# A change to a kernel

A Trainium2 kernel in raw Bass. Each change is traced through the code before it is run; then its result is given, and at the end why.

## The inputs

From the reference program:

~~~python
D_MODEL = 1024
BATCH = 1
SEQ = 512
DEPTH = 2
DEC_BATCH = 8
DEC_SEQ = 16
PAST_LEN = 256
CHUNK = 64
Q_BLOCK = 128
N_A = DEPTH // 2
N_B = DEPTH - N_A
SB_HEADS = 16
SB_HEAD_DIM = D_MODEL // SB_HEADS
SB_WIDTH = SB_HEADS * SB_HEAD_DIM
DA_HEADS = 8
DA_HEAD_DIM = D_MODEL // (2 * DA_HEADS)
DA_V_DIM = 2 * DA_HEAD_DIM
DA_WIDTH = DA_HEADS * DA_V_DIM
DA_QK_WIDTH = DA_HEADS * 2 * DA_HEAD_DIM
ROT_DIM = DA_HEAD_DIM // 4
ROPE_THETA = 500000.0
NORM_EPS = 1e-6
MASK_VALUE = -1e30
kernel_name = "yoco_stickbreak_diffattn_stream_step"
_drawn_inputs = setup_inputs
def setup_inputs(seed: int = 0) -> dict:
    key = jax.random.key(seed)
    ks = jax.random.split(key, 32)
    f32 = jnp.float32
    D = D_MODEL
    sd = D ** -0.5
    def nrm(k, shape, s=1.0):
        return jax.random.normal(k, shape, f32) * s
    def gain(k, shape):
        return 1.0 + 0.05 * jax.random.normal(k, shape, f32)
    return {
        "x_prompt": nrm(ks[0], (BATCH, SEQ, D)),
        "x_sample": nrm(ks[1], (DEC_BATCH, DEC_SEQ, D)),
        "c_prompt": nrm(ks[2], (BATCH, D)),
        "c_sample": nrm(ks[3], (DEC_BATCH, D)),
        "cache_a_k": nrm(ks[4], (N_A, DEC_BATCH, PAST_LEN, SB_HEADS, SB_HEAD_DIM)),
        "cache_a_v": nrm(ks[5], (N_A, DEC_BATCH, PAST_LEN, SB_HEADS, SB_HEAD_DIM)),
        "cache_b_k": nrm(ks[6], (DEC_BATCH, PAST_LEN, DA_HEADS, 2, DA_HEAD_DIM)),
        "cache_b_v": nrm(ks[7], (DEC_BATCH, PAST_LEN, DA_HEADS, DA_V_DIM)),
        "ln_pre_a": gain(ks[8], (N_A, D)),
        "ln_post_a": gain(ks[9], (N_A, D)),
        "mod_w_a": nrm(ks[10], (N_A, D, 3 * D), sd),
        "mod_b_a": nrm(ks[11], (N_A, 3 * D), 0.02),
        "w_in_a": nrm(ks[12], (N_A, D, 4 * SB_WIDTH), sd),
        "w_out_a": nrm(ks[13], (N_A, SB_WIDTH, D), SB_WIDTH ** -0.5),
        "ln_kv": gain(ks[14], (D,)),
        "mod_w_kv": nrm(ks[15], (D, 2 * D), sd),
        "mod_b_kv": nrm(ks[16], (2 * D,), 0.02),
        "w_kv_b": nrm(ks[17], (D, DA_QK_WIDTH + DA_WIDTH), sd),
        "ln_pre_b": gain(ks[18], (N_B, D)),
        "ln_post_b": gain(ks[19], (N_B, D)),
        "mod_w_b": nrm(ks[20], (N_B, D, 3 * D), sd),
        "mod_b_b": nrm(ks[21], (N_B, 3 * D), 0.02),
        "w_in_b": nrm(ks[22], (N_B, D, DA_QK_WIDTH + DA_WIDTH), sd),
        "w_out_b": nrm(ks[23], (N_B, DA_WIDTH, D), DA_WIDTH ** -0.5),
        "lambda_q1": nrm(ks[24], (N_B, DA_HEAD_DIM), 0.1),
        "lambda_k1": nrm(ks[25], (N_B, DA_HEAD_DIM), 0.1),
        "lambda_q2": nrm(ks[26], (N_B, DA_HEAD_DIM), 0.1),
        "lambda_k2": nrm(ks[27], (N_B, DA_HEAD_DIM), 0.1),
        "subln_b": gain(ks[28], (N_B, DA_V_DIM)),
    }
def setup_inputs(seed=0):
    import zlib
    import numpy as np
    out = dict(_drawn_inputs(seed))
    spreads = {}
    factors = {'mod_b_kv': 2.701, 'lambda_q1': 5.746, 'lambda_k1': 8.0}
    for name, (base, spread) in spreads.items():
        noise = np.random.default_rng([zlib.crc32(name.encode()), seed]).standard_normal(out[name].shape)
        drawn = base * np.exp(spread * noise) if base else spread * noise
        out[name] = __import__('jax').numpy.asarray(drawn.astype(out[name].dtype))
    for name, factor in factors.items():
        out[name] = (out[name] * factor).astype(out[name].dtype)
    return out
~~~

## The kernel

This version passes the check below. Parts that the changes do not touch are left out, as marked.

~~~python
import math
from contextlib import ExitStack
import numpy as np
import concourse.bass as bass
from concourse import mybir
from concourse.alu_op_type import AluOpType as ALU
F32 = mybir.dt.float32
BF16 = mybir.dt.bfloat16
F32R = mybir.dt.float32r
ACT = mybir.ActivationFunctionType
AX = mybir.AxisListType
P = 128
D = 1024
KT = D // P
SEQ = 512
NT = SEQ // P
NSEQ = 8
NEW = 16
TT = NT + 1
TOK = TT * P
PAST = 256
PK = PAST // P
KEYS = PAST + NEW
PAIRS = 8
HD = 64
NC = 512
ROWS = 1 + NSEQ
# ... lines 28 to 30 left out
ROT = HD // 4
HALF = ROT // 2
LAMBDA_INIT = 0.8 - 0.6 * math.exp(-0.3)
HEAD = 8
UNITS = [(h, i) for i in (3, 2, 1, 0) for h in (0, 1)]
KB = 256
C_ID, C_SEL, C_EXP, C_EXS, C_COS, C_SIN, C_M0, C_M1 = 0, 128, 137, 265, 393, 433, 473, 474
C_PAIR = 475
C_N = C_PAIR + 2 * P
# ... lines 40 to 50 left out
        pos = (P * i + p) if i < NT else PAST + p % NEW
# ... lines 52 to 65 left out
def build(nc, i, o):
    ctx = ExitStack()
    with ctx:
# ... lines 69 to 78 left out
        X, RA, RB, RC, RD, KN = (region(20) for _ in range(6))
        WR, RH = region(16), region(5)
# ... lines 81 to 84 left out
        def sub(r, a, n):
            return r[:, int(a * KB):int(a * KB) + n]
# ... lines 87 to 94 left out
        mraw = [cut(WR, 8 + 4 * b, k=2, n=NC) for b in range(2)]
        G = [sb(f"gate_{l}", [P, 2, D]) for l in "ab"]
        modT = sb("modT", [P, 6, KT, ROWS])
        const = sb("const", [P, C_N])
        ident = const[:, C_ID:C_ID + P]
        maskf = cut(WR, 12, n=3 * P + NEW)
        maskb = sb("maskb", [P, 2 * P + NEW + P], BF16)
# ... lines 102 to 112 left out
        subs = sb("subs", [P, 1])
        first = [cut(r, 0, k=KT, n=NC) for r in (RA, RB, RC, RD)]
# ... lines 115 to 122 stand in the diff
        kbT, qbT, vb, kbn, qbn, obuf = feat(RA), feat(RB), tok(RD), tok(KN), tok(X), tok(X)
        ysb = tok(KN)
        junk = [sub(RH, 2 * b, NC) for b in range(2)]
        qz = cut(WR, 8, b=2, h=2, n=NC)
# ... lines 127 to 134 left out
        qb = cut(X, 17, k=PAIRS, n=32)
# ... lines 136 to 144 left out
        gate0 = G[0][:, :, :].rearrange("p a n -> p (a n)")
        spr, cmat, osb = cut(gate0, 0, g=2, n=KEYS), cut(gate0, 3, g=2, n=P), cut(gate0, 4, b=2, n=2 * P)
        sq = cut(gate0, 0, b=2, n=D)
        ps = [ctx.enter_context(nc.psum_tensor(f"bank{b}", [P, NC], F32)) for b in range(8)]
# ... lines 149 to 179 left out
        SL = 4
        A0, YA, B0, YB = 0, 6, 8, 14
        dst_of = {"ak": knat, "av": v, "aq": qnat, "bk": kbn, "bv": vb, "bq": qbn}
        freed, count = {}, {"act": 0, "dve": 0}
        for ci, (kind, _, _) in enumerate(chunks):
            for t in range(TT):
                engines = ("act", "dve") if kind[0] == "y" else (("act", "dve")[t % 2],)
# ... lines 187 to 190 left out
        mods = [("a", i["mod_w_a"][0], c) for c in range(6)] + [("kv", i["mod_w_kv"], c) for c in range(4)] \
            + [("b", i["mod_w_b"][0], c) for c in range(6)]
        order = [0, 1, 2, 3, 4, 5, 14, 15, 6, 7, 8, 9, 10, 11, 12, 13]
        tasks, task_end = [], []
# ... lines 195 to 200 stand in the diff
        s_maskb, s_silu_c, s_cz, s_lam, s_lamx, s_sub = (sem(n) for n in (
# ... lines 202 to 204 left out
        s_whi, s_wlo, s_wu = sem("w_high"), sem("w_low"), sem("w_slot_used")
        s_mu, s_macc, s_msum, s_mout, s_mdone = (sem(n) for n in (
            "mod_slot_used", "mod_first_summed", "mod_partial_read", "mod_out", "mod_read"))
        s_dve = sem("dve_chain")
        s_ss, s_var, s_sqrt, s_xh = sem("squares_summed"), sem("variance"), sem("sqrt_done"), sem("normed_ready")
        s_tr, s_trA, s_trV = sem("transposed"), sem("transposed_read_act"), sem("transposed_read_dve")
        s_pj, s_pjA, s_pjV = sem("projected"), sem("projected_read_act"), sem("projected_read_dve")
        s_hhi, s_hlo = sem("h_high"), sem("h_low")
        s_stored = {n: sem("stored_" + n) for n in ("ak", "av", "bk", "bv")}
        s_rot = sem("rotated")
        s_yv, s_ysr, s_x2, s_xr, s_xs = (sem(n) for n in (
            "y_variance", "y_sqrt", "x_updated", "x_back", "x_spilled"))
        s_gact, s_gate = sem("gate_silu"), sem("gated")
        s_zero = sem("zeroed")
        s_gw = [[sem(f"g_weights_in{l}{b}") for b in range(2)] for l in "ab"]
        s_ghi, s_glo, s_g, s_gr = ([sem(f"g_{n}_{l}") for l in "ab"] for n in ("w_high", "w_low", "projected", "read"))
        a_qz, a_vst, a_z, a_sig, a_ex, a_mul, a_t, a_at, a_av, a_or = (sem("a_" + n) for n in (
            "q_staged", "v_staged", "z_ready", "sigmoids", "scanned", "a_ready", "t_ready", "at_ready", "o_ready", "o_read"))
        c_kt, c_krA, c_krV, c_q, c_z, c_sig, c_ex, c_mul, c_t, c_at, c_av, c_or = (sem("c_" + n) for n in (
            "k_transposed", "k_read_act", "k_read_dve", "q_staged", "z_ready", "sigmoids", "scanned",
            "a_ready", "t_ready", "at_ready", "o_ready", "o_read"))
# ... lines 226 to 234 left out
        s_osq, s_oss, s_ov, s_osr, s_og, s_oin, s_out = (sem(n) for n in (
            "o_squares", "o_sums", "o_var", "o_sqrt", "o_scaled", "o_sample_in", "y_stored"))
        def wait_slot_used(eng, n):
            ci, s = divmod(n, SL)
            if s == SL - 1:
                eng.wait_ge(s_pj, TT * (ci + 1))
            else:
                eng.wait_ge(s_wu, (SL - 1) * ci + s + 1)
        def wait_read(eng, ci, t):
            for e, v_ in freed[ci, t]:
                eng.wait_ge({"act": s_pjA, "dve": s_pjV}[e], v_)
# ... lines 246 to 292 stand in the diff
            sp.dma_start(cin, i["cT"]).then_inc(s_c, 16)
            sp.dma_start(const[:, :], i["consts"]).then_inc(s_const, 16)
            sp.dma_start(first[0], i["mod_w_a"][0].rearrange("(k p) n -> p k n", p=P)[:, :, 0:NC]).then_inc(s_first[0], 16)
# ... lines 296 to 404 left out
        def _(pool):
# ... lines 406 to 408 left out
            def zero(a):
                zeros[0] += 1
                nc.gpsimd.memset(a, 0.0).then_inc(s_zero, 1)
                pool.wait_ge(s_zero, zeros[0])
# ... lines 413 to 422 left out
            def stage_new(s, b, kt_src, q_src, kt_dst, q_dst, done, z_done):
                pool.wait_ge(z_done, s * 2 + HEAD)
                new = bass.ds(s * NEW + SEQ, NEW)
                copies = [(kt_dst[b][:, :, PAST:KEYS], kt_src[:, :, new]), (q_dst[0:HD, :, 0:NEW], q_src[0:HD, :, new]),
                          (q_dst[HD:P, :, NEW:32], q_src[HD:P, :, new])]
                for n, (dst, src) in enumerate(copies):
                    nc.gpsimd.tensor_copy(dst, src).then_inc(done, 1)
# ... lines 430 to 442 stand in the diff
                    stage_q(p, b, qT, a_qz, a_z, 8)
# ... lines 444 to 447 left out
            zero(qb)
# ... lines 449 to 463 stand in the diff
            pool.wait_ge(b_or, HEAD + NT * PAIRS)
            zero(qbb)
            zero(swT[:, :, P:WTW])
# ... lines 467 to 470 left out
        def _(act):
# ... lines 472 to 486 left out
            def w_high(n):
                if n >= SL * len(chunks):
                    return
                act.wait_ge(s_w[n % 2], 16 * (n // 2 + 1))
                if n >= 2:
                    wait_slot_used(act, n - 2)
                nc.scalar.activation(whl[:, n % 2, 0, :], wraw[n % 2], ACT.Copy).then_inc(s_whi, 1)
            def h_high(name, k):
                split_ready(act, name, k)
                nc.scalar.activation(hhi[:, k, :], h_src[name][:, k, :], ACT.Copy).then_inc(s_hhi, 1)
            def read(ci):
                kind, c = chunks[ci][0], chunks[ci][2]
                for t in range(TT):
                    for e, v_ in freed[ci, t]:
# ... lines 501 to 506 left out
                                                 accum_out=ysq[:, c, t:t + 1]).then_inc(s_pjA, 1)
# ... lines 508 to 544 stand in the diff
                nc.scalar.activation(whl[:, b, 0, :], wraw[b], ACT.Copy).then_inc(s_ghi[l], 1)
# ... lines 546 to 552 stand in the diff
                w = P * (UNITS[u][1] + 1)
# ... lines 554 to 616 left out
            for k in range(KT):
                nc.scalar.activation(gT[:, k, :], gT[:, k, :], ACT.Silu).then_inc(s_gact, 1)
# ... lines 619 to 621 left out
            stream(YA, B0)
            def y_root(layer):
                act.wait_ge(s_yv, layer + 1)
                nc.scalar.activation(yvar[:, 2, :], yvar[:, 1, :], ACT.Sqrt).then_inc(s_ysr, 1)
# ... lines 626 to 643 stand in the diff
                act.wait_ge(b_t, p * NT + (HEAD + u - 1))
# ... lines 645 to 726 left out
        def _(dve):
# ... lines 728 to 735 left out
            nc.vector.memset(cT[:, :, ROWS:32], 0.0).then_inc(s_cz, 1)
            def norm(stage, dst):
                a, b = TT * stage, TT * (stage + 1)
                dve.wait_ge(s_ss, b)
                nc.vector.tensor_scalar(ss[:, a:b], ss[:, a:b], 1.0 / D, EPS, ALU.mult, ALU.add).then_inc(s_var, 1)
                dve.wait_ge(s_sqrt, stage + 1)
                link(nc.vector.reciprocal(rstd[:, a:b], ss[:, a:b]))
# ... lines 743 to 756 stand in the diff
                dve.wait_ge(s_mout, n + 1)
                if c < 4:
                    vi = {"a": 0, "kv": 2, "b": 4}[group] + c // 2
# ... lines 760 to 766 stand in the diff
                        link(nc.vector.tensor_tensor(dst, src, bias, ALU.add))
                        ln = lnT[:, vi // 2, k].unsqueeze(2).to_broadcast([P, 4, ROWS])
                        link(nc.vector.tensor_scalar(dst, dst, 1.0, None, ALU.add))
                        nc.vector.tensor_tensor(dst, dst, ln, ALU.mult).then_inc(s_mdone, 1)
# ... lines 771 to 777 left out
            def w_low(n):
                if n >= SL * len(chunks):
                    return
                dve.wait_ge(s_whi, n + 1)
                nc.vector.tensor_tensor(whl[:, n % 2, 1, :], wraw[n % 2], whl[:, n % 2, 0, :].bitcast(F32), ALU.subtract)\
                    .then_inc(s_wlo, 1)
            def h_low(name, k):
                dve.wait_ge(s_hhi, H_BASE[name] + k + 1)
                nc.vector.tensor_tensor(hlo[:, k, :], h_src[name][:, k, :], hhi[:, k, :].bitcast(F32), ALU.subtract)\
                    .then_inc(s_hlo, 1)
            def read(ci):
                kind, c = chunks[ci][0], chunks[ci][2]
                for t in range(TT):
                    for e, v_ in freed[ci, t]:
# ... lines 792 to 794 left out
                        if kind[0] == "y":
                            dst = ysb[:, t, NC * c:NC * (c + 1)]
                            dve.wait_ge(s_pjA, freed[ci, t][0][1])
                        else:
                            dst = dst_of[kind][:, t, NC * (c % 2):NC * (c % 2 + 1)]
                        if kind[0] == "y":
                            gate = G[int(ci >= YB)][:, int(t == NT), NC * c:NC * (c + 1)]
# ... lines 802 to 826 stand in the diff
            dve.wait_ge(s_lamx, 1)
# ... lines 828 to 836 left out
            norm(0, xh)
# ... lines 838 to 887 stand in the diff
                nc.vector.tensor_tensor(whl[:, b, 1, :], wraw[b], whl[:, b, 0, :].bitcast(F32), ALU.subtract)\
                    .then_inc(s_glo[l], 1)
            def scan(p, u):
# ... lines 891 to 893 left out
                st = stay[:, u % 4, w - 1:0:-1]
# ... lines 895 to 973 left out
            def residual(layer):
                dve.wait_ge(s_pjA, freed[(YA, YB)[layer] + 1, TT - 1][0][1])
                link(nc.vector.tensor_tensor(yvar[:, 0, :], ysq[:, 0, :], ysq[:, 1, :], ALU.add))
                nc.vector.tensor_scalar(yvar[:, 1, :], yvar[:, 0, :], 1.0 / D, EPS, ALU.mult, ALU.add).then_inc(s_yv, 1)
# ... lines 978 to 980 left out
                dve.wait_ge(s_pjV, freed[(YA, YB)[layer] + 1, TT - 1][1][1])
                for t in range(TT):
# ... lines 983 to 1006 stand in the diff
# ... lines 1007 to 1068 left out
            for t in range(TT):
                dve.wait_ge(s_osq, t + 1)
                nc.vector.tensor_reduce(small[:, 8 * t:8 * t + 8], sq[:, t % 2, :].rearrange("p (h e) -> p h e", h=PAIRS),
                                        AX.X, ALU.add).then_inc(s_oss, 1)
            dve.wait_ge(s_oss, TT)
# ... lines 1074 to 1087 stand in the diff
            stream(YB, len(chunks))
            residual(1)
        @block.tensor
        def _(pe):
            for s in (a_z, a_t, a_av, c_kt, c_z, c_t, c_av, b_s, b_t, b_o, d_kt, d_s, d_wt, d_o, *s_g):
                pe.sem_inc(s, HEAD)
            mm, tp = nc.tensor.matmul, nc.tensor.transpose
            def parts(out, a, w, start, stop):
                (ah, al), (wh, wl) = a, w
                mm(out, ah, wh, start=start, stop=False)
                mm(out, ah, wl, start=False, stop=False)
# ... lines 1099 to 1115 stand in the diff
                if n >= 2:
# ... lines 1117 to 1150 stand in the diff
                    pe.wait_ge(s_wlo, n + 1)
# ... lines 1152 to 1157 stand in the diff
                                wait_read(pe, ci - 1, t)
                            tt = slice(P * t, P * (t + 1))
                            last = parts(ps[t][:, :], (hhi[:, k, tt], hlo[:, k, tt]), (w[0][:, kk, :], w[1][:, kk, :]),
                                         k == 0, k == KT - 1)
                            if k == KT - 1:
                                last.then_inc(s_pj, 1)
                    if s < SL - 1:
                        last.then_inc(s_wu, 1)
                    if ci < YA:
# ... lines 1167 to 1187 stand in the diff
                    pe.wait_ge(s_glo[l], p + (HEAD + 1))
                if kq == 0:
                    pe.wait_ge(s_gr[l], p * 2 + (HEAD + half))
                w = [whl[:, b, a, :].rearrange("p (k n) -> p k n", k=KT) for a in range(2)]
                for k in (2 * kq, 2 * kq + 1):
                    tt = slice(320 * half, 320 * (half + 1))
                    last = parts(ps[7][:, 0:320], (w[0][:, k, :], w[1][:, k, :]), (hhi[:, k, tt], hlo[:, k, tt]),
                                 k == 0, k == KT - 1)
                if kq == 3:
# ... lines 1197 to 1203 stand in the diff
                w = P * (q + 1)
# ... lines 1205 to 1208 left out
                mm(ps[u % 4][:, P * q:w], identb, mask_sb, start=False, stop=True, skip_group_check=True).then_inc(a_z, 1)
# ... lines 1210 to 1298 left out
            pe.wait_ge(c_krA, HEAD + 2 * NSEQ)
# ... lines 1300 to 1314 stand in the diff
                w = P * (q + 1)
# ... lines 1316 to 1318 left out
                for c in range(2):
                    mm(ps[2 * (u % 2) + c][:, 0:w], qz[:, b, c, P * q:P * (q + 1)], kbT[:, p, 0:w], start=True, stop=True)
                    last = mm(ps[2 * (u % 2) + c][:, P * q:w], identb, mask_da, start=False, stop=True, skip_group_check=True)
# ... lines 1322 to 1386 left out
                    sample_b(it * 2 + b, b, True)
# ... lines 1388 to 1395 stand in the diff
         ("bk_p", (1, SEQ, 8, 2, HD)), ("bv_p", (1, SEQ, 8, P)), ("ak_s", (1, NSEQ, NEW, 16, HD)),
         ("av_s", (1, NSEQ, NEW, 16, HD)), ("bk_s", (NSEQ, NEW, 8, 2, HD)), ("bv_s", (NSEQ, NEW, 8, P))]
# ... lines 1398 to 1421 left out
~~~

## The check

Each version is built for the chip and then run in the instruction-level simulator with its race detector on. The run must end, and the outputs must be finite and agree with the reference within bounds. A version can fail by a data race, a semaphore race, a deadlock, NaN or inf, wrong values, a read of memory that it has not written, or a refusal by the build. The simulator fills memory that was never written with NaN and refuses most reads of bytes that still belong to an earlier tile.

## Change 1, to the kernel above

~~~diff
--- before.py
+++ after.py
@@ -115,8 +115,8 @@
         cT, cin = cut(RH, 0, k=KT, r=32), cut(RH, 1, k=KT, r=ROWS)
         lamv = cut(RH, 1.5, a=4, d=HD)
         gvec = [[sub(X, 8 * l + 4 * b, D) for b in range(2)] for l in range(2)]
-        def msum(pos):
-            return sub(RH, 3, NC) if pos % 2 == 0 else sub(RC, 16, NC) if pos < 4 else sub(X, 16, NC)
+        def msum(m):
+            return sub(RH, 3, NC) if m % 2 == 0 else sub(RC, 16, NC) if m < 4 else sub(X, 16, NC)
         xh, h32a = tok(KN), feat(RB)
         kT, qT, gT, v, knat, qnat = feat(RA), feat(RB), feat(RC), tok(RD), tok(KN), tok(RC)
         xh2, hkv32, hb32 = tok(RC), feat(RD), feat(RB)
@@ -195,6 +195,10 @@
         for pos, m in enumerate(order):
             tasks += [(pos, r) for r in range(1 if mods[m][2] < 4 else 2)]
             task_end.append(len(tasks))
+        def sum_of(pos):
+            return pos if pos < 4 else 4 + (pos - 4) // 2
+        def mod_bank(n):
+            return ps[7] if n >= 4 else ps[2 + n % 2]
         def tasks_of(ci):
             return [n for n, (pos, _) in enumerate(tasks) if 0 <= ci < 6 and pos in (4 + 2 * ci, 5 + 2 * ci)]
         s_const, s_mask, s_x, s_c, s_vec = sem("const_in"), sem("mask_in"), sem("x_in"), sem("c_in"), sem("vectors_in")
@@ -246,47 +250,65 @@
         def wait_chunk_read(eng, ci):
             for t in (TT - 2, TT - 1):
                 wait_read(eng, ci, t)
-        STAGES = ("xa", "ka", "qa", "xb", "kb", "qb", "og")
-        GROUPS = [("s", 0), ("s", 1)] + [("p", k) for k in range(KT)]
+        ALL = [("s", 0), ("s", 1)] + [("p", k) for k in range(KT)]
+        HALVES = [[("s", j)] + [("p", 4 * j + k) for k in range(4)] for j in range(2)]
+        STAGES = [("xa", ALL, (6, 7)), ("ka", ALL, (6,)), ("q1a", HALVES[0], (6,)), ("q2a", HALVES[1], (0, 1, 2, 3)),
+                  ("xb", ALL, (5, 6, 7)), ("kb", ALL, (5, 6, 7)), ("q1b", HALVES[0], (5, 6, 7)), ("q2b", HALVES[1], (0, 1, 2, 3)),
+                  ("og", ALL[2:] + ALL[:2], (5, 6, 7))]
         tr_of, uses = {}, []
-        for st in STAGES:
+        for st, groups, banks in STAGES:
             tr_of[st] = []
-            for g, (kind, k) in enumerate(GROUPS):
+            for g, grp in enumerate(groups):
                 affine = st in ("xa", "xb")
-                engines = ["dve"] if (affine and kind == "s") or st == "og" else ["act", "dve"] if st == "xb" \
+                engines = ["dve"] if (affine and grp[0] == "s") or st == "og" else ["act", "dve"] if st == "xb" \
                     else [("act", "dve")[g % 2]]
-                tr_of[st].append((len(uses), engines))
-                uses.append(engines)
+                tr_of[st].append((len(uses), grp))
+                uses.append((engines, banks[g % len(banks)]))
         def tr_done(n, e):
-            return sum(e in u for u in uses[:n + 1])
+            return sum(e in u for u, _ in uses[:n + 1])
         def wait_tr_read(eng, n):
-            for e in uses[n]:
+            for e in uses[n][0]:
                 eng.wait_ge({"act": s_trA, "dve": s_trV}[e], tr_done(n, e))
+        def wait_group_read(eng, st, grp):
+            wait_tr_read(eng, next(n for n, g in tr_of[st] if g == grp))
         def wait_stage_read(eng, st):
             n = tr_of[st][-1][0]
             for e, s_ in (("act", s_trA), ("dve", s_trV)):
                 if tr_done(n, e):
                     eng.wait_ge(s_, tr_done(n, e))
-        def tr_dst(dst, g):
-            kind, k = GROUPS[g]
+        def tr_dst(dst, grp):
+            kind, k = grp
             return dst[:, k, 0:SEQ] if kind == "p" else dst[:, 4 * k:4 * k + 4, SEQ:TOK]
-        def tr_bank(n, g):
-            b = ps[n % 4]
-            return b[:, :] if GROUPS[g][0] == "p" else b[:, :].rearrange("p (a n) -> p a n", a=4)
+        def tr_bank(n, grp):
+            b = ps[uses[n][1]]
+            return b[:, :] if grp[0] == "p" else b[:, :].rearrange("p (a n) -> p a n", a=4)
+        beside = {}
+        for k, idx in ((0, 5), (0, 6), (1, 7), (1, 8), (2, 9)):
+            beside.setdefault((A0, k), []).append(("xa", idx))
+            beside.setdefault((B0, k), []).append(("xb", idx))
+        for idx in range(len(ALL)):
+            beside.setdefault((A0 + 2, idx + 1) if idx < 7 else (A0 + 3, idx - 6), []).append(("ka", idx))
+            beside.setdefault((YB - 2, idx // 2), []).append(("kb", idx))
+        for idx in range(len(HALVES[0])):
+            beside.setdefault((YA - 1, idx + 1), []).append(("q1a", idx))
+            beside.setdefault((YB - 1, idx + 3), []).append(("q1b", idx))
         H_BASE = {"xa": 0, "ya": KT, "kv": 2 * KT, "b": 3 * KT, "yb": 4 * KT}
         h_src = {"xa": h32a, "ya": feat(RB), "kv": hkv32, "b": hb32, "yb": gT}
         def split_ready(eng, name, k):
             if name in ("xa", "kv"):
                 st = "xa" if name == "xa" else "xb"
-                wait_tr_read(eng, tr_of[st][2 + k][0])
-                wait_tr_read(eng, tr_of[st][k // 4][0])
+                wait_group_read(eng, st, ("p", k))
+                wait_group_read(eng, st, ("s", k // 4))
             elif name == "ya":
                 eng.wait_ge(s_gate, k + 1)
             elif name == "b":
                 wait_slot_used(eng, SL * 11 + k // 2)
             else:
-                wait_tr_read(eng, tr_of["og"][2 + k][0])
-                wait_tr_read(eng, tr_of["og"][k // 4][0])
+                wait_group_read(eng, "og", ("p", k))
+                wait_group_read(eng, "og", ("s", k // 4))
+        tr_out = {"ka": kT, "q1a": qT, "kb": kbT, "q1b": qbT}
+        def beside_slot(n):
+            return [g for k in (2 * (n % SL), 2 * (n % SL) + 1) for g in beside.get((n // SL, k), []) if g[0] in tr_out]
         block = ctx.enter_context(nc.Block())
         @block.sync
         def _(sp):
@@ -430,13 +452,12 @@
                     pool.wait_ge(done, s * 3 + (HEAD + n + 1))
             store("ak", knat, 1)
             store("av", v, 3)
-            wait_chunk_read(pool, 5)
-            wait_stage_read(pool, "qa")
-            pool.wait_ge(s_mdone, len(tasks))
-            pool.wait_ge(s_stored["ak"], 32)
+            pool.wait_ge(s_mu, SL * YA)
             for b in range(2):
                 zero(qz[HD:P, b, 0, :])
                 zero(qz[0:HD, b, 1, :])
+            wait_stage_read(pool, "q2a")
+            pool.wait_ge(s_stored["ak"], 32)
             with pool.Fori(0, PAIRS // 2) as it:
                 for b in range(2):
                     p = it * 2 + b
@@ -449,15 +470,15 @@
             with pool.Fori(0, NSEQ // 2) as it:
                 for b in range(2):
                     stage_new(it * 2 + b, b, kT, qT, ktc, qb, c_q, c_z)
+            pool.wait_ge(c_t, HEAD + 2 * NSEQ)
+            for b in range(2):
+                zero(qz[HD:P, b, 0, :])
+                zero(qz[0:HD, b, 1, :])
             pool.wait_ge(s_rot, 1)
             store("bk", kbn, 9)
             store("bv", vb, 11)
-            wait_chunk_read(pool, 13)
-            wait_stage_read(pool, "qb")
+            wait_stage_read(pool, "q2b")
             pool.wait_ge(s_stored["bk"], 32)
-            for b in range(2):
-                zero(qz[HD:P, b, 0, :])
-                zero(qz[0:HD, b, 1, :])
             with pool.Fori(0, PAIRS // 2) as it:
                 for b in range(2):
                     stage_q(it * 2 + b, b, qbT, b_qz, b_s, NT)
@@ -508,37 +529,43 @@
                         else:
                             nc.scalar.activation(dst_of[kind][:, t, NC * (c % 2):NC * (c % 2 + 1)], ps[t][:, :],
                                                  ACT.Copy).then_inc(s_pjA, 1)
-            def stream(c0, c1):
+            def read_group(stage, idx, dst):
+                n, grp = tr_of[stage][idx]
+                if "act" in uses[n][0]:
+                    act.wait_ge(s_tr, n + 1)
+                    nc.scalar.activation(tr_dst(dst, grp), tr_bank(n, grp), ACT.Copy).then_inc(s_trA, 1)
+            def stream(c0, c1, split=1):
                 for n in range(SL * c0, SL * c1):
-                    if n + 1 < SL * c1:
+                    if SL * c0 + split <= n + 1 < SL * c1:
                         w_high(n + 1)
+                    for stage, idx in beside_slot(n):
+                        read_group(stage, idx, tr_out[stage])
                     if n % SL == SL - 1:
                         read(n // SL)
                     if n // SL == 11:
                         for k in range(2 * (n % SL), 2 * (n % SL) + 2):
                             h_high("b", k)
-            def read_transposes(stage, dst):
-                for g, (n, es) in enumerate(tr_of[stage]):
-                    if "act" in es:
-                        act.wait_ge(s_tr, n + 1)
-                        nc.scalar.activation(tr_dst(dst, g), tr_bank(n, g), ACT.Copy).then_inc(s_trA, 1)
             def affine(dst, k, bank, vs):
                 nc.scalar.activation(dst, bank, ACT.Identity, bias=modT[:, vs, k, 0:1], scale=modT[:, vs + 1, k, 0:1])\
                     .then_inc(s_trA, 1)
             act.wait_ge(s_x, 32)
             square_sums(0, xh, lambda t: None)
             w_high(0)
+            w_high(1)
             act.wait_ge(s_mdone, 4)
-            for g, (n, es) in enumerate(tr_of["xa"]):
-                if "act" in es:
-                    act.wait_ge(s_tr, n + 1)
-                    affine(h32a[:, GROUPS[g][1], 0:SEQ], GROUPS[g][1], tr_bank(n, g), 0)
-            for k in range(KT):
-                h_high("xa", k)
-            stream(A0, YA)
+            def modulate(stage, name, dst, vs):
+                for idx, (n, (kind, k)) in enumerate(tr_of[stage]):
+                    if "act" in uses[n][0]:
+                        act.wait_ge(s_tr, n + 1)
+                        affine(dst[:, k, 0:SEQ], k, tr_bank(n, (kind, k)), vs)
+                    if idx >= 3:
+                        h_high(name, idx - 3)
+                h_high(name, KT - 1)
+            modulate("xa", "xa", h32a, 0)
+            stream(A0, YA, 2)
+            for idx in range(len(HALVES[1])):
+                read_group("q2a", idx, qT)
             act.wait_ge(s_stored["ak"], 32)
-            read_transposes("ka", kT)
-            read_transposes("qa", qT)
             def g_high(l, p, b):
                 act.wait_ge(s_gw[l][b], (p - b) * 8 + 16)
                 act.wait_ge(s_g[l], p * 2 + (HEAD - 2))
@@ -546,7 +573,7 @@
             def read_g(l, p, half):
                 act.wait_ge(s_g[l], p * 2 + (HEAD + half + 1))
                 nc.scalar.activation(gT[:, p, 320 * half:320 * (half + 1)], ps[7][:, 0:320], ACT.Copy).then_inc(s_gr[l], 1)
-            wait_stage_read(act, "qa")
+            wait_stage_read(act, "q2a")
             wait_chunk_read(act, 5)
             act.wait_ge(s_mdone, len(tasks))
             def sig(p, u):
@@ -626,18 +653,14 @@
             y_root(0)
             square_sums(1, xh2, lambda t: act.wait_ge(s_x2, t + 1))
             w_high(SL * B0)
-            for g, (n, es) in enumerate(tr_of["xb"]):
-                if "act" in es:
-                    act.wait_ge(s_tr, n + 1)
-                    affine(hkv32[:, GROUPS[g][1], 0:SEQ], GROUPS[g][1], tr_bank(n, g), 2)
-            for k in range(KT):
-                h_high("kv", k)
+            w_high(SL * B0 + 1)
+            modulate("xb", "kv", hkv32, 2)
             act.wait_ge(s_xs, 16 * TT)
-            stream(B0, YB)
-            read_transposes("kb", kbT)
-            read_transposes("qb", qbT)
+            stream(B0, YB, 2)
+            for idx in range(len(HALVES[1])):
+                read_group("q2b", idx, qbT)
             act.wait_ge(s_stored["bk"], 32)
-            wait_stage_read(act, "qb")
+            wait_stage_read(act, "q2b")
             def exps(p, u):
                 w = P * (NT - u)
                 act.wait_ge(b_nb, p * NT + (HEAD + u + 1))
@@ -743,14 +766,14 @@
                 for t in range(TT):
                     nc.vector.tensor_scalar(dst[:, t, :], x[:, t, :], rstd[:, a + t:a + t + 1], None, ALU.mult)\
                         .then_inc(s_xh, 1)
-            def read_partial(pos):
-                if pos >= 2:
-                    dve.wait_ge(s_mout, task_end[pos - 2])
-                if pos < 4:
-                    dve.wait_ge(s_macc, pos + 1)
+            def read_partial(m):
+                if m >= 2:
+                    dve.wait_ge(s_mout, task_end[m - 2 if m < 6 else 2 * m - 7])
+                if m < 4:
+                    dve.wait_ge(s_macc, m + 1)
                 else:
-                    dve.wait_ge(s_mu, SL * ((pos - 4) // 2 + 1))
-                nc.vector.tensor_copy(msum(pos), ps[5 + pos % 2][:, :]).then_inc(s_msum, 1)
+                    dve.wait_ge(s_mu, SL * (m - 3))
+                nc.vector.tensor_copy(msum(m), ps[m % 2 if m < 4 else 5][:, :]).then_inc(s_msum, 1)
             def finish_task(n):
                 pos, r = tasks[n]
                 group, _, c = mods[order[pos]]
@@ -760,7 +783,7 @@
                     k = slice(4 * (c % 2), 4 * (c % 2) + 4)
                     dst = modT[:, vi, k, :]
                     bias = biasT[:, vi, k].unsqueeze(2).to_broadcast([P, 4, ROWS])
-                    src = ps[7][:, 0:4 * ROWS].rearrange("p (k r) -> p k r", k=4)
+                    src = mod_bank(n)[:, 0:4 * ROWS].rearrange("p (k r) -> p k r", k=4)
                     if vi % 2 == 0:
                         nc.vector.tensor_tensor(dst, src, bias, ALU.add).then_inc(s_mdone, 1)
                     else:
@@ -802,25 +825,34 @@
                             nc.vector.tensor_tensor(dst, ps[t][:, :], gate, ALU.mult).then_inc(s_pjV, 1)
                         else:
                             nc.vector.tensor_copy(dst, ps[t][:, :]).then_inc(s_pjV, 1)
-            def stream(c0, c1):
+            def read_group(stage, idx, dst):
+                n, grp = tr_of[stage][idx]
+                if "dve" in uses[n][0]:
+                    dve.wait_ge(s_tr, n + 1)
+                    nc.vector.tensor_copy(tr_dst(dst, grp), tr_bank(n, grp)).then_inc(s_trV, 1)
+            def stream(c0, c1, split=1):
                 for n in range(SL * c0, SL * c1):
                     ci, s = divmod(n, SL)
-                    if n + 1 < SL * c1:
+                    if SL * c0 + split <= n + 1 < SL * c1:
                         w_low(n + 1)
+                    if n == SL * (YB - 1):
+                        wait_chunk_read(dve, YB - 2)
+                        rotate(qbn, gate0, 0, PAIRS)
+                    for stage, idx in beside_slot(n):
+                        read_group(stage, idx, tr_out[stage])
                     todo = tasks_of(ci - 1) if ci < YA else []
                     if s < len(todo):
                         finish_task(todo[s])
                     if s == SL - 1:
                         if ci < YA:
-                            read_partial(4 + 2 * ci)
-                            read_partial(5 + 2 * ci)
+                            read_partial(4 + ci)
                         read(ci)
                     if ci == 11:
                         h_low("b", 2 * s)
                         h_low("b", 2 * s + 1)
                     if n == SL * 10 - 1:
                         wait_chunk_read(dve, 9)
-                        rotate(kbn, WR[:, 8 * KB:16 * KB])
+                        rotate(kbn, gate0, 0, 2 * PAIRS)
             dve.wait_ge(s_vec, 64)
             link(nc.vector.tensor_tensor(lamv[:, 0:3:2, :], lamv[:, 0:3:2, :], lamv[:, 1:4:2, :], ALU.mult))
             nc.vector.tensor_reduce(small[:, 0:2], lamv[:, 0:3:2, :], AX.X, ALU.add).then_inc(s_lam, 1)
@@ -838,50 +870,47 @@
             for n in range(1, 4):
                 read_partial(n)
                 finish_task(n)
-            dve.wait_ge(s_mask, 16)
-            nc.vector.tensor_copy(maskb[:, :], maskf).then_inc(s_maskb, 1)
-            def sample_affine(dst, n, g, vs):
-                j = GROUPS[g][1]
+                if n == 1:
+                    dve.wait_ge(s_mask, 16)
+                    nc.vector.tensor_copy(maskb[:, :], maskf).then_inc(s_maskb, 1)
+            def sample_affine(dst, n, j, vs):
                 k = slice(4 * j, 4 * j + 4)
                 d = dst[:, k, SEQ:TOK].rearrange("p k (s q) -> p k s q", s=NSEQ)
-                src = ps[n % 4][:, :].rearrange("p (k s q) -> p k s q", k=4, q=NEW)
+                src = ps[uses[n][1]][:, :].rearrange("p (k s q) -> p k s q", k=4, q=NEW)
                 sc, sh = (modT[:, vs + a, k, 1:ROWS].unsqueeze(3).to_broadcast([P, 4, NSEQ, NEW]) for a in (1, 0))
                 link(nc.vector.tensor_tensor(d, src, sc, ALU.mult))
                 return nc.vector.tensor_tensor(d, d, sh, ALU.add)
-            def prompt_affine(dst, n, g, vs):
-                k = GROUPS[g][1]
-                return nc.vector.tensor_scalar(dst[:, k, 0:SEQ], tr_bank(n, g), modT[:, vs + 1, k, 0:1],
+            def prompt_affine(dst, n, k, vs):
+                return nc.vector.tensor_scalar(dst[:, k, 0:SEQ], ps[uses[n][1]][:, :], modT[:, vs + 1, k, 0:1],
                                                modT[:, vs, k, 0:1], ALU.mult, ALU.add)
             w_low(0)
-            for g, (n, es) in enumerate(tr_of["xa"]):
-                if "dve" in es:
+            w_low(1)
+            for idx, (n, (kind, k)) in enumerate(tr_of["xa"]):
+                if "dve" in uses[n][0]:
                     dve.wait_ge(s_tr, n + 1)
-                    (prompt_affine if GROUPS[g][0] == "p" else sample_affine)(h32a, n, g, 0).then_inc(s_trV, 1)
-            for k in range(KT):
-                h_low("xa", k)
-            def read_transposes(stage, dst):
-                for g, (n, es) in enumerate(tr_of[stage]):
-                    if "dve" in es:
-                        dve.wait_ge(s_tr, n + 1)
-                        nc.vector.tensor_copy(tr_dst(dst, g), tr_bank(n, g)).then_inc(s_trV, 1)
-            def rotate(a, tmp):
-                h4 = a.rearrange("p t (k d) -> p t k d", d=HD)
+                    (prompt_affine if kind == "p" else sample_affine)(h32a, n, k, 0).then_inc(s_trV, 1)
+                if idx >= 3:
+                    h_low("xa", idx - 3)
+            h_low("xa", KT - 1)
+            def rotate(a, tmp, c0, c1):
+                c = c1 - c0
+                h4 = a[:, :, HD * c0:HD * c1].rearrange("p t (k d) -> p t k d", d=HD)
                 x1, x2 = h4[:, :, :, 0:HALF], h4[:, :, :, HALF:ROT]
-                cs, sn = (const[:, c0:c0 + TT * HALF].rearrange("p (t d) -> p t d", t=TT).unsqueeze(2)
-                          .to_broadcast([P, TT, 2 * PAIRS, HALF]) for c0 in (C_COS, C_SIN))
-                tm = [tmp[:, TT * P * n_:TT * P * (n_ + 1)].rearrange("p (t k d) -> p t k d", t=TT, k=2 * PAIRS)
-                      for n_ in range(3)]
+                cs, sn = (const[:, c_:c_ + TT * HALF].rearrange("p (t d) -> p t d", t=TT).unsqueeze(2)
+                          .to_broadcast([P, TT, c, HALF]) for c_ in (C_COS, C_SIN))
+                size = TT * c * HALF
+                tm = [tmp[:, size * n_:size * (n_ + 1)].rearrange("p (t k d) -> p t k d", t=TT, k=c) for n_ in range(3)]
                 nc.vector.tensor_tensor(tm[0], x1, cs, ALU.mult)
                 nc.vector.tensor_tensor(tm[1], x2, sn, ALU.mult)
                 link(nc.vector.tensor_tensor(tm[2], x1, sn, ALU.mult))
                 link(nc.vector.tensor_tensor(x1, tm[0], tm[1], ALU.subtract))
                 link(nc.vector.tensor_tensor(tm[0], x2, cs, ALU.mult))
                 nc.vector.tensor_tensor(x2, tm[2], tm[0], ALU.add).then_inc(s_rot, 1)
-            stream(A0, YA)
+            stream(A0, YA, 2)
             for n in tasks_of(YA - 1):
                 finish_task(n)
-            read_transposes("ka", kT)
-            read_transposes("qa", qT)
+            for idx in range(len(HALVES[1])):
+                read_group("q2a", idx, qT)
             dve.wait_ge(s_stored["ak"], 32)
             def g_low(l, p, b):
                 dve.wait_ge(s_ghi[l], p + (HEAD + 1))
@@ -983,24 +1012,26 @@
                     nc.vector.scalar_tensor_tensor(x[:, t, :], ysb[:, t, :], yvar[:, 0, t:t + 1], x[:, t, :],
                                                    ALU.mult, ALU.add).then_inc(s_x2, 1)
             residual(0)
+            w_low(SL * B0)
             norm(1, xh2)
-            w_low(SL * B0)
-            for g, (n, es) in enumerate(tr_of["xb"]):
+            w_low(SL * B0 + 1)
+            for idx, (n, (kind, k)) in enumerate(tr_of["xb"]):
                 dve.wait_ge(s_tr, n + 1)
-                if GROUPS[g][0] == "p":
+                if kind == "p":
                     dve.wait_ge(s_trA, tr_done(n, "act"))
-                    prompt_affine(hb32, n, g, 4).then_inc(s_trV, 1)
+                    prompt_affine(hb32, n, k, 4).then_inc(s_trV, 1)
                 else:
-                    sample_affine(hkv32, n, g, 2)
-                    sample_affine(hb32, n, g, 4).then_inc(s_trV, 1)
-            for k in range(KT):
-                h_low("kv", k)
+                    sample_affine(hkv32, n, k, 2)
+                    sample_affine(hb32, n, k, 4).then_inc(s_trV, 1)
+                if idx >= 3:
+                    h_low("kv", idx - 3)
+            h_low("kv", KT - 1)
             dve.wait_ge(s_xs, 16 * TT)
-            stream(B0, YB)
-            wait_chunk_read(dve, 13)
-            rotate(qbn, WR[:, 8 * KB:16 * KB])
-            read_transposes("kb", kbT)
-            read_transposes("qb", qbT)
+            stream(B0, YB, 2)
+            wait_chunk_read(dve, YB - 1)
+            rotate(qbn, gate0, PAIRS, 2 * PAIRS)
+            for idx in range(len(HALVES[1])):
+                read_group("q2b", idx, qbT)
             dve.wait_ge(s_stored["bk"], 32)
             def maxes(p, u):
                 w = P * (NT - u)
@@ -1074,14 +1105,14 @@
             nc.vector.tensor_scalar(small[:, 0:40], small[:, 0:40], 1.0 / P, EPS, ALU.mult, ALU.add).then_inc(s_ov, 1)
             dve.wait_ge(s_osr, 1)
             link(nc.vector.reciprocal(small[:, 0:40], small[:, 0:40]))
-            for t in reversed(range(TT)):
+            for t in range(TT):
                 o3 = obuf[:, t, :].rearrange("p (h e) -> p h e", h=PAIRS)
                 nc.vector.tensor_tensor(o3, o3, small[:, 8 * t:8 * t + 8].unsqueeze(2).to_broadcast([P, PAIRS, P]), ALU.mult)\
                     .then_inc(s_og, 1)
-            for g, (n, es) in enumerate(tr_of["og"]):
+            for n, grp in tr_of["og"]:
                 dve.wait_ge(s_tr, n + 1)
-                dve.wait_ge(s_gact, KT + (KT if g < 2 else GROUPS[g][1] + 1))
-                nc.vector.scalar_tensor_tensor(tr_dst(gT, g), tr_bank(n, g), subs[:, 0:1], tr_dst(gT, g), ALU.mult, ALU.mult)\
+                dve.wait_ge(s_gact, KT + (KT if grp[0] == "s" else grp[1] + 1))
+                nc.vector.scalar_tensor_tensor(tr_dst(gT, grp), tr_bank(n, grp), subs[:, 0:1], tr_dst(gT, grp), ALU.mult, ALU.mult)\
                     .then_inc(s_trV, 1)
             for k in range(KT):
                 h_low("yb", k)
@@ -1099,17 +1130,18 @@
                 return mm(out, al, wh, start=False, stop=stop)
             def second(n):
                 pos, r = tasks[n]
-                pe.wait_ge(s_msum, pos + 1)
+                pe.wait_ge(s_msum, sum_of(pos) + 1)
                 if n:
                     pe.wait_ge(s_mdone, n)
-                m, c = msum(pos), mods[order[pos]][2]
+                m, c, bank = msum(sum_of(pos)), mods[order[pos]][2], mod_bank(n)
+                rows = slice(0, P) if pos < 4 else slice(HD * (pos % 2), HD * (pos % 2) + HD)
                 if c < 4:
                     for f in range(4):
-                        last = mm(ps[7][:, ROWS * f:ROWS * (f + 1)], m[:, P * f:P * (f + 1)],
-                                  const[:, C_SEL:C_SEL + ROWS], start=True, stop=True)
+                        last = mm(bank[:, ROWS * f:ROWS * (f + 1)], m[rows, P * f:P * (f + 1)],
+                                  const[rows, C_SEL:C_SEL + ROWS], start=True, stop=True)
                 else:
                     c0 = (C_EXP, C_EXS)[r]
-                    last = mm(ps[7][:, :], const[:, c0:c0 + P], m, start=True, stop=True)
+                    last = mm(bank[:, :], const[rows, c0:c0 + P], m[rows], start=True, stop=True)
                 last.then_inc(s_mout, 1)
             def first_mod(n):
                 pe.wait_ge(s_first[n], 16)
@@ -1117,34 +1149,35 @@
                     pe.wait_ge(s_msum, n - 1)
                 for kk in range(2):
                     for j in range(4):
-                        last = mm(ps[5 + n % 2][32 * j:32 * j + 32, :], cT[:, 4 * kk + j, :], first[n][:, 4 * kk + j, :],
+                        last = mm(ps[n % 2][32 * j:32 * j + 32, :], cT[:, 4 * kk + j, :], first[n][:, 4 * kk + j, :],
                                   start=kk == 0, stop=kk == 1)
                 last.then_inc(s_macc, 1)
             def side_mods(ci, s):
                 n = SL * ci + s
-                if s == 0:
-                    pe.wait_ge(s_msum, 4 + 2 * ci)
+                if s == 0 and ci:
+                    pe.wait_ge(s_msum, 4 + ci)
                 for b in range(2):
                     pe.wait_ge(s_mw[b], 16 * (n + 1))
                     for kk in range(2):
-                        k = 2 * s + kk
-                        j = (k + 2 * b) % 4
-                        last = mm(ps[5 + b][32 * j:32 * j + 32, :], cT[:, k, :], mraw[b][:, kk, :],
-                                  start=k < 4, stop=k >= 4, skip_group_check=True)
+                        j = 2 * b + kk
+                        last = mm(ps[5][32 * j:32 * j + 32, :], cT[:, 2 * s + kk, :], mraw[b][:, kk, :],
+                                  start=s == 0, stop=s == SL - 1, skip_group_check=True)
                 last.then_inc(s_mu, 1)
-            def transposes(stage, src, ready=None, after=None):
-                for g, (n, es) in enumerate(tr_of[stage]):
-                    if after is not None and g < 4:
-                        wait_read(pe, after, n % 4)
-                    if n >= 4:
-                        wait_tr_read(pe, n - 4)
-                    kind, k = GROUPS[g]
-                    for b in range(4):
-                        t, f = (b, k) if kind == "p" else (NT, 4 * k + b)
-                        if ready is not None:
-                            ready(t)
-                        last = tp(ps[n % 4][:, P * b:P * (b + 1)], src[:, t, P * f:P * (f + 1)], ident)
-                    last.then_inc(s_tr, 1)
+            def turn(stage, idx):
+                src = tr_src[stage]
+                n, (kind, k) = tr_of[stage][idx]
+                same = [m for m in range(n) if uses[m][1] == uses[n][1]]
+                if same:
+                    wait_tr_read(pe, same[-1])
+                for b in range(4):
+                    t, f = (b, k) if kind == "p" else (NT, 4 * k + b)
+                    if stage in ("xa", "xb"):
+                        pe.wait_ge(s_xh, (TT if stage == "xb" else 0) + t + 1)
+                    last = tp(ps[uses[n][1]][:, P * b:P * (b + 1)], src[:, t, P * f:P * (f + 1)], ident)
+                last.then_inc(s_tr, 1)
+            tr_src = {"xa": xh, "ka": knat, "q1a": qnat, "q2a": qnat, "xb": xh2, "kb": kbn, "q1b": qbn, "q2b": qbn, "og": obuf}
+            natural_ready = {"ka": lambda: wait_chunk_read(pe, A0 + 1), "q1a": lambda: wait_chunk_read(pe, YA - 2),
+                             "kb": lambda: pe.wait_ge(s_rot, 1), "q1b": lambda: pe.wait_ge(s_rot, 2)}
             def project(ci, name):
                 for s in range(SL):
                     n = SL * ci + s
@@ -1152,6 +1185,10 @@
                     w = [whl[:, n % 2, a, :].rearrange("p (k n) -> p k n", k=2) for a in range(2)]
                     for kk in range(2):
                         k = 2 * s + kk
+                        for stage, idx in beside.get((ci, k), []):
+                            if idx == 0:
+                                natural_ready[stage]()
+                            turn(stage, idx)
                         pe.wait_ge(s_hlo, H_BASE[name] + k + 1)
                         for t in range(TT):
                             if k == 0 and ci:
@@ -1167,21 +1204,23 @@
                         side_mods(ci, s)
                     todo = tasks_of(ci - 1) if ci < YA else []
                     if s < len(todo):
+                        if todo[s] == 4:
+                            wait_stage_read(pe, "xa")
                         second(todo[s])
             pe.wait_ge(s_silu_c, 1)
             pe.wait_ge(s_const, 16)
             for n in range(4):
                 first_mod(n)
                 second(n)
-            transposes("xa", xh, lambda t: pe.wait_ge(s_xh, t + 1))
-            wait_stage_read(pe, "xa")
+            for idx in range(5):
+                turn("xa", idx)
             for ci in range(A0, YA):
                 project(ci, "xa")
             for n in tasks_of(YA - 1):
                 second(n)
-            transposes("ka", knat, after=5)
-            wait_chunk_read(pe, 5)
-            transposes("qa", qnat)
+            wait_chunk_read(pe, YA - 1)
+            for idx in range(len(HALVES[1])):
+                turn("q2a", idx)
             def gate(l, p, b, n):
                 half, kq = divmod(n, 4)
                 if n == 0:
@@ -1197,7 +1236,7 @@
                     last.then_inc(s_g[l], 1)
             pe.wait_ge(s_mdone, len(tasks))
             pe.wait_ge(s_maskb, 1)
-            wait_stage_read(pe, "qa")
+            wait_stage_read(pe, "q2a")
             pe.wait_ge(s_zero, 4)
             def scores_a(p, b, u):
                 h, q = UNITS[u]
@@ -1300,15 +1339,15 @@
             pe.wait_ge(c_krV, HEAD + 2 * NSEQ)
             for ci in range(YA, B0):
                 project(ci, "ya")
-            transposes("xb", xh2, lambda t: pe.wait_ge(s_xh, TT + t + 1), after=B0 - 1)
-            wait_stage_read(pe, "xb")
+            for idx in range(5):
+                turn("xb", idx)
             for ci in range(B0, YB):
                 project(ci, "kv" if ci < B0 + 4 else "b")
-            pe.wait_ge(s_rot, 1)
-            transposes("kb", kbn, after=YB - 1)
-            pe.wait_ge(s_rot, 2)
-            transposes("qb", qbn)
-            wait_stage_read(pe, "qb")
+            pe.wait_ge(s_rot, 3)
+            wait_chunk_read(pe, YB - 1)
+            for idx in range(len(HALVES[1])):
+                turn("q2b", idx)
+            wait_stage_read(pe, "q2b")
             pe.wait_ge(s_zero, 9)
             def scores_b(p, b, u):
                 q = NT - 1 - u
@@ -1388,8 +1427,10 @@
             sample_b(NSEQ - 2, 0, True)
             sample_b(NSEQ - 1, 1, False)
             pe.wait_ge(d_or, HEAD + NSEQ)
-            transposes("og", obuf, lambda t: pe.wait_ge(s_og, TT - t))
-            wait_stage_read(pe, "og")
+            pe.wait_ge(s_gr[1], HEAD + 2 * PAIRS)
+            for idx in range(len(ALL)):
+                pe.wait_ge(s_og, NT if idx < KT else TT)
+                turn("og", idx)
             for ci in range(YB, len(chunks)):
                 project(ci, "yb")
 _OUTS = [("y_p", (1, SEQ, D)), ("y_s", (NSEQ, NEW, D)), ("ak_p", (1, 1, SEQ, 16, HD)), ("av_p", (1, 1, SEQ, 16, HD)),
~~~

### Trace

1. Hunks in order.
 - `msum(m)` is indexed by sum instead of position (RH, RC, X slots).
 - `sum_of` and `mod_bank` are new: ps[7], or ps[2..3] for tasks 0..3.
 - STAGES carries groups and banks per stage; `beside` places transposes inside projections; `tr_bank` uses `uses[n][1]`.
 - Pool: the qz zeros move, the first after `s_mu >= SL*YA`, the second after `c_t`.
 - ACT: `read_group`, `stream(..., split)`, `modulate`.
 - DVE: `read_partial`, `finish_task`, `stream` with rotate in halves on gate0, the og order.
 - PE: `second`, `first_mod`, `side_mods`, `turn`, `project`, and the og wait on `s_gr`.

2. Side modulation arithmetic. `side_mods` now writes ps[5] rows 32j with j = 2b+kk, so b=0 fills rows 0-63 and b=1 rows 64-127. Each quadrant is started at s=0 and stopped at s=3, accumulating k = kk, 2+kk, 4+kk, 6+kk: all eight k over two strips. `rows = slice(HD*(pos%2), +HD)` picks strip pair b. `const[rows, C_SEL..]` is the selector; its construction is left out, but each strip selected a row modulo 32 before, so a 64-row half sums two strips. Operand and selector start at the same partition, 0 or 64. Does start=True clear another group? The Trainium skill's PSUM page says the clear is per bank and quadrant, so four quadrants stay independent. K=64 at base 64 is a row tile; consecutive `second` calls with different row tiles both write ps[7], but `pe.wait_ge(s_mdone, n)` separates them: the earlier output has been read first. Closed.

3. Counts. `sum_of`: pos 4,5 → 4, pos 14,15 → 9. The sums total ten, each with one `s_msum` increment. `side_mods` at s=0 with ci=1 waits `s_msum >= 5`: sum 4 read. At ci=0, bank 5 has no earlier writer in the new scheme (first_mod uses 0 and 1). `read_partial(m)` waits `s_mout >= task_end[m-2 if m<6 else 2m-7]`: m=4→2, m=5→3, m=6→5 (sum 4's second position), m=9→11 (sum 7 covers 10,11). This matches slot reuse by parity: m=4 shares X slot 16 with m=6, m=5 shares RH with m=3. DVE reads `SL*(m-3)`: m=4 → 4. RH slot 3 and m=0→2 wait task_end[0]. Good.

4. Banks 0-3 at the start. first_mod n uses ps[n%2] and n=2 waits `s_msum >= 1`; seconds 0..3 use ps[2], ps[3]. Project ci=0 writes ps[0..4] at k=0 with no read wait (`k == 0 and ci`). Have bank 0/1's partials and 2/3's results been read? The second for n=3 waits `s_msum >= 4`, so banks 0 and 1 are read. Bank 3's result (task 3) is read by DVE finish_task(3) incrementing s_mdone to 4. project waits `s_hlo >= 1`, after h_low("xa",0) on DVE, which follows finish_task(3) in DVE order and after ACT's `s_mdone >= 4` through h_high. Closed.

5. "xa" uses banks 6,7 alternately, idx 0..9. idx 0..4 are turned before project; 5,6 at k=0, 7,8 at k=1, 9 at k=2. turn idx waits on the reader of idx-2. Does h_hi progress? `h_high("xa", 0)` at idx 3 needs ("p",0), idx 2, and ("s",0), idx 0. DVE and ACT alternate by g; h_low(k) is issued at idx k+3 and needs hhi k. ACT at idx 3 does h_high(0), waiting on DVE idx 2? Engines: g odd → dve, even → act; s groups dve. At idx=4 ACT reads p2, h_high(1) needs p1 (idx 3, dve). DVE at idx 3 reads idx 3 first, then h_low(0) waits for hhi 0. PE turns up to idx 4 freely, with banks freed by idx 0-2. Project k=0 turns 5,6 first: turn 5 waits idx 3's reader, turn 6 waits idx 4's, then hlo 1. ACT h_high(2) at idx 5 needs p2 (idx 4). DVE at idx 4 does h_low(1). k=1 turns 7,8: 8 waits idx 6 read; ACT reads idx 6 and before that does h_high(2) at idx 5, which needs only idx 4. h_high(3) at idx 6 needs p3, idx 5 by DVE; DVE reaches idx 5 after h_low(1). No cycle. h_high(4) needs ("s",1), idx 1. Last: h_high(7) needs idx 9. Closed.

6. Weight slots. `w_high(0), w_high(1)` precede, stream starts with split 2: w_high(n+1) for n+1>=2. PE's `s_wlo >= n+1` gets 0 and 1. At B0 w_high(SL*B0+1) waits slot n-2 = SL*B0-1, s==3, so `s_pj >= TT*B0`: done by "ya" projection. For YA and YB, split=1 leaves n+1 >= SL*c0+1; the first w_high there is unseen or unchanged.

7. First-task bank switch: `if todo[s]==4: wait_stage_read(pe,"xa")` before ps[7]. Task 4 falls in ci=1, s=0; xa all turned by then. Bank 6 then serves ka and q1a, while ps[7] serves modulation.

8. Stage "ka". Sites: (2,1..7) idx 0..6, (3,0) ← idx... `idx < 7` gives (A0+2, idx+1), else (A0+3, idx-6): idx 7→k 1, 8→2, 9→3. Readers by `beside_slot(n)`, slot s covers k=2s,2s+1. All on bank 6 so each turn waits its predecessor's reader. At (2,2): turn waits ACT's read of idx 0, in ACT slot n=8, after w_high(9). w_high(9) waits slot 7: `s_pj>=TT*2`, done. Next slot n=9: w_high(10) waits slot 8 used, s_wu, incremented after k=1 of ci 2. ACT in slot 9 reads the k=3 group, DVE the k=2 one; PE at k=2 needs w 9: given earlier. At slot 10, ACT w_high(11) waits slot 9 used: PE at k=2,3 needs idx 0 (slot 8, read) and idx 1. Fine. On slot 11, w_high(12) waits slot 10, fine; then the groups, then read(2). idx 5 → k=6. DVE: slot 8 groups, then finish_task, and task seconds run after project's slot: consistent order. DVE at s=3 `read_partial(4+ci)` after groups. Closed.

9. kT = feat(RA), and first[0] in RA is long used. But qT=feat(RB) overlays h32a=feat(RB). q1a is read at ci=5 (k=1..5), into qT; h32a was last read by h_low("xa",7), done before. RA and RB have no other printed holder then. knat=tok(KN) overlays xh=tok(KN): chunk 0's reads write knat. xh is read by turn("xa", 5..9) during project(0), all before k=2 of chunk 0; the reads of chunk 0 follow s_pj, after k=7 on PE. Closed. X slot 16 and gvec: gvec occupies X 0..15. qnat=tok(RC) against msum's RC 16: tok RC spans 20 units, qnat written at chunk 4; sum 1 and 3? m=1,3 are odd → m=1 %2 != 0 and <4 → RC 16; first[2] in RC spans k=8×512 = 16 units. Fine. Odd m>=4 use X 16, even use RH 3: step 3's pairing by parity still holds.

10. qz = cut(WR, 8) overlaps mraw (WR 8..15) and maskf (WR 12..13.6). Pool zeros wait `s_mu >= SL*YA`=24: all mraw consumed. maskf is copied into maskb at n==1, before mraw[1] loads? The mraw DMA gate sits in a left-out SP line, and the copy moved earlier, so it only becomes safer. The other printed user of WR 8.. was rotate's tmp; it is now gate0.

11. rotate tmp in gate0: size TT*c*8 = 640 per array for c=16, 1920 floats against 2048: fits. Who else holds gate0 then? G[0] was layer a's gate, read by `read(ci)` for YA chunks, ended before B0. spr, cmat, osb overlay gate0 in attention: spr and osb belong to `c`/`d` samples. Is sq=cut(gate0,0) at the end; and square_sums(1)'s scratch? Its destination is xh2. spr/cmat/osb for a phase are left out; G[0] must hold the gate at YA, yet c samples precede YA, and finish_task for "a" gates runs by ci 5... "a" c=4,5 are tasks pos 4,5, so G[0] would be filled before the c samples; hence those overlays belong to phase d, after rotate. Closed on printed order.

12. Second qz zeros: after `c_t >= HEAD+2*NSEQ` meaning c-phase transposes are done. Counts: zeros 4 + qb (5) + 4 = 9, PE waits `s_zero >= 9`. Why c_t: some c tile lives in WR 8..15, freed by its transposition; those lines are left out. Is WR 8.. written between c and the b phase? wraw/whl positions are left out; rotate was the printed user.

13. "kb" at (YB-2=12, idx//2): two per k, k 0..4, natural_ready `s_rot>=1`. rotate(kbn) occurs at n == 39, end of ci 9 on DVE, fine. But rotate(kbn) uses s_rot 1, qbn halves 2, 3. DVE at n == 52: `wait_chunk_read(dve, 12)`, i.e. first q chunk; rotate(qbn,0,8) → s_rot 2; q1b at (13, 3..7), banks 5,6,7. HALVES[0] q1b needs heads in columns 0..511: k 0..3, s 0: columns 0..511. Matches chunk 12. DVE before rotate issues w_low(53), needing s_whi; PE at k<3 does not need rot. chunk 13's reads write columns 512..1023; separate. kbT=feat(RA), qbT=feat(RB) against hb32=feat(RB)! h_src["b"]=hb32 is split at ci==11 (`h_high("b",k)`, `h_low`), q1b written at ci 13. Closed. kbT RA: kT finished. In ci 12, three banks: turn idx 3 at k=1 waits idx 0's reader, in slot 48: ACT w_high(49) then groups k=0,1. idx 3 is in the same slot, ordered after idx 0. Fine.

14. Does split "b" of hhi coexist? `wait_slot_used(SL*11+k//2)` unchanged. xb on banks 5,6,7: earlier ps[7] gate reads `s_gr[0]` and c/a attention users of 5-7; the PE awaits only c_krA/V printed, but "ya" projection preceded by gated reads via s_gate, whose chain depends on attention output; d-phase users similarly precede og through `d_or` and new `s_gr[1]`. xb idx sites (B0, 0..2) mirror xa, with both engines: p groups wait ACT then DVE, so h_high(kv,k) needs DVE's trV for p k. ACT at idx 3 needs idx 2 both; DVE idx 2 precedes its h_low. Turn idx 5 waits idx 2 readers. No cycle. xh2=tok(RC), hkv32=feat(RD), vb=tok(RD): chunk reads of bv come at ci 10-11, later.

15. Engine `og`: reversed p first, waits `s_og>=NT`, then TT for s. DVE t order now 0..4, matching. split_ready "yb" k needs the s groups, idx 8,9. Gains use `s_gact >= KT+k+1`. q2a banks 0..3 after wait_chunk_read(5), with attention following `wait_stage_read q2a`; q2a's s group idx 0 covers features 4..7. wait_stage_read counts are cumulative, q1a included.

16. Forecast: nothing traced fails. The riskiest access is q1b's transposition of half-rotated qbn during chunk 13, closed by `pe.wait_ge(s_rot, 2)` and the 512-column split. Residual doubt lies in the left-out owners of WR, gate0 and banks 5-7.

Verdict before the run: it passes the check (chance of passing: 70 in 100).

### Result

The version deadlocked.

~~~text
DeadlockException: Deadlock detected!
simulate(): machine quiescent with 26 timeline(s) still parked — deadlock:
  core 0 I-1734: parked on SemWait { wait: SyncWait { sync_type: semaphore, id: 130, ant_name: Some("variance"), wait_mode: sem_ge_imm, wait_value: Some(2), wait_reg: None }, receive_overhead_ns: 8 }
  core 0 I-315: parked on SemWait { wait: SyncWait { sync_type: semaphore, id: 121, ant_name: Some("w_low"), wait_mode: sem_ge_imm, wait_value: Some(33), wait_reg: None }, receive_overhead_ns: 0 }
  core 0 I-3301: parked on SemWait { wait: SyncWait { sync_type: semaphore, id: 120, ant_name: Some("w_high"), wait_mode: sem_ge_imm, wait_value: Some(33), wait_reg: None }, receive_overhead_ns: 7 }
[cut]
~~~

## Trying a fix

The cut message shows waits on `variance` >= 2, `w_high` >= 33 and `w_low` >= 33, without naming engines. With B0 = 8, weight slot `SL * B0` is 32, so `w_low(32)` waits for `w_high` 33. The change placed that call before `norm(1, xh2)`. Only this `norm` raises `s_var` to 2. ACT runs `square_sums(1, ...)` first, whose left-out body likely holds the variance wait, and issues `w_high(SL * B0)` only afterwards. Thus DVE waits for ACT's conversion while ACT waits for DVE's variance. The `w_low` 33 wait is likely the reload of the raw slot. The repair lets the variance come first. Hoisting `w_high` would also break the cycle, but would rest on left-out load order; restoring one DVE line does not. The start already runs `norm(0, xh)` before `w_low(0)`.

~~~diff
--- before.py
+++ after.py
@@ -1013,6 +1013,6 @@
                                                    ALU.mult, ALU.add).then_inc(s_x2, 1)
             residual(0)
+            norm(1, xh2)
             w_low(SL * B0)
-            norm(1, xh2)
             w_low(SL * B0 + 1)
             for idx, (n, (kind, k)) in enumerate(tr_of["xb"]):
~~~

DVE now publishes the second variance before it needs `w_high` 33, so ACT can finish `square_sums(1, ...)` and issue both early conversions. Counts, slots and memory regions stay unchanged. The second conversion still needs its raw load, which must not wait for the x spill. The main doubt is a fault later in the run that this deadlock hid, in the bank 5 to 7 transposes, gate0 scratch or qz zeroing. Chance of passing: 70 in 100.

The patched version passed the check.

The run confirms that with `norm(1, xh2)` first the cycle is gone, and that no later fault stops this check; the patched version was not run on a chip. The patch cures the fault and gives up the earlier place of `w_low(SL * B0)`. ACT's order was another place to mend. The forecast's "must not wait for the x spill" is a guess: what the spill waits for is left out.

## Why change 1 failed

The deciding rule comes from the code and the message: each engine meets its waits in program order. Before the change ACT had the same order, but DVE ran `norm(1, xh2)` ahead of `w_low(SL * B0)`, which kept the two exchanges from crossing. The Trainium skill's page on hangs names an unsatisfiable set of semaphore waits as a cause, so a chip would hang too (not run).

The trace in hindsight. Step 6 was incomplete. It checked `w_high(SL*B0+1)` only for slot reuse ("waits slot n-2 = SL*B0-1") and never asked where `w_high(SL * B0)` stands on ACT and its partner `w_low(SL * B0)` on DVE. Step 1 also omitted that move from its DVE line, so no step visited it.

`norm` increments `s_var` and then waits for `s_sqrt`, so another engine takes part between the two. ACT's printed order is `square_sums(1, ...)` and then `w_high(SL * B0)`. The body of `square_sums` is left out, so that it holds ACT's wait for the variance is inferred; the parked wait on `variance` >= 2 and the pass after the swap of two DVE lines bear it out. Beside the hunk's new DVE order, that wait makes the two exchanges cross. The patched version has the order of the layer-0 start again.

Step 14 examined a possible cycle between ACT and DVE only in the "xb" groups, after the point where both engines were already stuck. Step 16's "nothing traced fails" rested on those gaps. Step 3 also misread `msum`, without bearing on this failure: m=4 and m=6 share RH 3, m=5 takes X 16, and m=3 takes RC 16, as the slots in step 9 say.

To carry over. When a change moves a waiting call on one engine ahead of a block that exchanges semaphores with another engine, list both engines' orders there and check that the awaited increment does not sit behind something the moved-over block must still produce.
